# A change to a kernel

A Trainium2 kernel in Tile for eight cores. Each change is traced through the code before it is run; then its result is given, and at the end why.

## The inputs

From the reference program:

~~~python
D_MODEL = 1024
BATCH = 1
SEQ = 256
DEPTH = 2
HEAD_DIM = 64
NORM_EPS = 1e-6
NEG = -1e30
N_EVEN = (DEPTH + 1) // 2
N_ODD = DEPTH // 2
A_HEADS = 8
A_PATTERNS = ((128, 1), (512, 4), (2048, 16))
A_WIDTH = A_HEADS * HEAD_DIM
B_HEADS = 8
B_Q_LORA = D_MODEL // 4
B_KV_LORA = D_MODEL // 8
B_NOPE = HEAD_DIM
B_ROPE = HEAD_DIM // 2
B_V = HEAD_DIM
B_QBLOCK = 128
ROPE_THETA = 10000.0
B_WIDTH = B_HEADS * B_V
IN_E_WIDTH = 3 * A_WIDTH + B_Q_LORA + B_KV_LORA + B_ROPE
MIX_E_WIDTH = A_WIDTH + B_WIDTH
C_HEADS = D_MODEL // HEAD_DIM
C_WIDTH = C_HEADS * HEAD_DIM
GRID_W = 64
NA_ROWS = 8
NA_COLS = 16
NA_KEY_COLS = 2 * NA_COLS
D_FF = ((8 * D_MODEL // 3 + 255) // 256) * 256
N_EXPERTS = 8
TOP_K = 2
D_FF_EXPERT = 7 * D_MODEL // 2
kernel_name = "hybrid_dilated_mla_natten_moe_encoder"
_drawn_inputs = setup_float32
def setup_float32(seed: int = 0) -> dict:
    key = jax.random.key(0)
    keys = iter(jax.random.split(key, 32))
    f32 = jnp.float32
    def normal(shape, fan_in):
        return jax.random.normal(next(keys), shape, f32) * (fan_in ** -0.5)
    def gain(shape):
        return 1.0 + 0.05 * jax.random.normal(next(keys), shape, f32)
    return {
        "x": jax.random.normal(next(keys), (BATCH, SEQ, D_MODEL), f32),
        "ln_mix_e": gain((N_EVEN, D_MODEL)),
        "w_in_e": normal((N_EVEN, D_MODEL, IN_E_WIDTH), D_MODEL),
        "mla_q_norm": gain((N_EVEN, B_Q_LORA)),
        "mla_w_uq": normal((N_EVEN, B_Q_LORA, B_HEADS * (B_NOPE + B_ROPE)), B_Q_LORA),
        "mla_kv_norm": gain((N_EVEN, B_KV_LORA)),
        "mla_w_ukv": normal((N_EVEN, B_KV_LORA, B_HEADS * (B_NOPE + B_V)), B_KV_LORA),
        "w_out_e": normal((N_EVEN, MIX_E_WIDTH, D_MODEL), MIX_E_WIDTH),
        "ln_ffn_e": gain((N_EVEN, D_MODEL)),
        "ffn_w_gate": normal((N_EVEN, D_MODEL, D_FF), D_MODEL),
        "ffn_w_up": normal((N_EVEN, D_MODEL, D_FF), D_MODEL),
        "ffn_w_down": normal((N_EVEN, D_FF, D_MODEL), D_FF),
        "ln_mix_o": gain((N_ODD, D_MODEL)),
        "na_w_qkv": normal((N_ODD, D_MODEL, 3 * C_WIDTH), D_MODEL),
        "na_rpb": 0.1 * jax.random.normal(next(keys), (N_ODD, C_HEADS, 2 * NA_ROWS - 1, 2 * NA_COLS - 1), f32),
        "na_w_out": normal((N_ODD, C_WIDTH, D_MODEL), C_WIDTH),
        "ln_ffn_o": gain((N_ODD, D_MODEL)),
        "moe_router": normal((N_ODD, D_MODEL, N_EXPERTS), D_MODEL),
        "moe_w_gate": normal((N_ODD, N_EXPERTS, D_MODEL, D_FF_EXPERT), D_MODEL),
        "moe_w_up": normal((N_ODD, N_EXPERTS, D_MODEL, D_FF_EXPERT), D_MODEL),
        "moe_w_down": normal((N_ODD, N_EXPERTS, D_FF_EXPERT, D_MODEL), D_FF_EXPERT),
        "ln_final": gain((D_MODEL,)),
    }
def setup_float32(seed=0):
    import zlib
    import numpy as np
    out = dict(_drawn_inputs(seed))
    spreads = {}
    factors = {'mla_q_norm': 4.611,
     'mla_kv_norm': 3.174,
     'ln_mix_o': 4.27,
     'na_rpb': 3.966,
     'ln_ffn_o': 3.456}
    for name, (base, spread) in spreads.items():
        noise = np.random.default_rng([zlib.crc32(name.encode()), seed]).standard_normal(out[name].shape)
        drawn = base * np.exp(spread * noise) if base else spread * noise
        out[name] = __import__('jax').numpy.asarray(drawn.astype(out[name].dtype))
    for name, factor in factors.items():
        out[name] = (out[name] * factor).astype(out[name].dtype)
    return out
def setup_inputs():
    return {k: jnp.asarray(v).astype(jnp.bfloat16) for k, v in setup_float32(0).items()}
~~~

## The kernel

This version passes the check below.

~~~python
import math
import numpy as np
import ml_dtypes
import concourse.bass as bass
import concourse.tile as tile
from concourse import mybir
F32 = mybir.dt.float32
BF = mybir.dt.bfloat16
HF = mybir.dt.float16
AF = mybir.ActivationFunctionType
OP = mybir.AluOpType
AX = mybir.AxisListType
GROUPS = [list(range(8))]
EPS = 1e-6
ALL = ("core_a", "core_b", "hbm")
def input_shard_spec():
    return {
        "mla_w_uq": (None, None, ALL),
        "mla_w_ukv": (None, None, ALL),
        "w_out_e": (None, None, ALL),
        "ln_ffn_e": (None, ALL),
        "ffn_w_gate": (None, None, ALL),
        "ffn_w_up": (None, None, ALL),
        "ffn_w_down": (None, ALL, None),
        "ln_mix_o": (None, ALL),
        "na_rpb": (None, ALL, None, None),
        "na_w_out": (None, None, ALL),
        "ln_ffn_o": (None, ALL),
        "moe_router": (None, ALL, None),
        "moe_w_gate": (None, ALL, None, None),
        "moe_w_up": (None, ALL, None, None),
        "moe_w_down": (None, ALL, None, None),
        "ln_final": (ALL,),
    }
def _bf(a):
    return np.asarray(a, np.float32).astype(ml_dtypes.bfloat16)
def _tables():
    t = {}
    i = np.arange(256)
    dist = np.abs(i[:, None] - i[None, :]).astype(np.float64)
    cnt = (dist <= 64).astype(np.float64) + (dist % 4 == 0) + (dist % 16 == 0)
    hi = np.zeros((8, 128, 2, 2, 256), ml_dtypes.bfloat16)
    for h in range(8):
        slope = 2.0 ** (-(h + 1))
        b = np.where(cnt > 0, -slope * dist + np.log(np.maximum(cnt, 1)), -1e30)
        bh = _bf(b)
        bl = _bf(np.where(cnt > 0, b - bh.astype(np.float64), 0.0))
        hi[h, :, 0] = bh.reshape(2, 128, 256).transpose(1, 0, 2)
        hi[h, :, 1] = bl.reshape(2, 128, 256).transpose(1, 0, 2)
    t["bias_a"] = hi
    f = 10000.0 ** (-np.arange(16) / 16.0)
    ang = i[None, :] * f[:, None]
    cos = np.concatenate([np.cos(ang)] * 2, 0)
    sin = np.concatenate([np.sin(ang)] * 2, 0)
    t["rope"] = np.concatenate([cos, sin], 0).astype(np.float32)
    eye = np.eye(128)
    rev = np.zeros((128, 128))
    for a in range(2):
        for c in range(64):
            rev[a * 64 + 63 - c, a * 64 + c] = 1.0
    dup = np.zeros((128, 64))
    for a in range(2):
        for b in range(2):
            dup[a * 32 + np.arange(32), b * 32 + np.arange(32)] = 1.0
    tri = np.triu(np.ones((128, 128)), 1)
    c = np.arange(64)
    st = np.clip(c - 8, 0, 48)
    ok = (c[None] >= st[:, None]) & (c[None] < st[:, None] + 16)
    mask = np.tile(np.where(ok[::-1], 0.0, -1e30), (2, 1))
    t["idb"] = _bf(np.concatenate([eye, dup], 1))
    t["cbf"] = _bf(np.concatenate([rev, tri, mask], 1))
    oh = np.zeros((8, 128, 2, 8), np.float32)
    for e in range(8):
        oh[e, :, :, e] = 1
    t["onehot"] = oh
    return t
def kernel(tc, ins, outs):
    from contextlib import ExitStack
    nc = tc.nc
    V, S, T, G, SP = nc.vector, nc.scalar, nc.tensor, nc.gpsimd, nc.sync
    tb = {k: nc.inline_tensor(v, name="tbl_" + k) for k, v in _tables().items()}
    pid = SP.partition_id()
    es = ExitStack()
    es.enter_context(tc.manual_schedule(engines={mybir.EngineType.PE, mybir.EngineType.Activation, mybir.EngineType.DVE, mybir.EngineType.Pool, mybir.EngineType.SP}))
    gup = es.enter_context(tc.tile_pool(name="gu", bufs=1))
    cst = es.enter_context(tc.tile_pool(name="cst", bufs=1))
    psm = es.enter_context(tc.psum_pool(name="psm", bufs=1))
    def bank(tag, shape=(128, 2, 256), dt=F32):
        return psm.tile(list(shape), dt, tag=tag, bufs={"mm": 4, "tr": 2, "y": 2}[tag], name=tag)
    gme = cst.tile([128, 8], BF, name="gme")
    G.dma_start(out=gme[:], in_=ins["ln_mix_e"][0].rearrange("(k p) -> p k", p=128))
    wz = cst.tile([128, 256], BF, name="wz")
    V.memset(wz[:], 0.0)
    zt = cst.tile([1, 2], F32, name="zt")
    G.memset(zt[:], 0.0)
    nhalf = cst.tile([128, 4], F32, name="nhalf")
    G.memset(nhalf[:], -0.5)
    onesf = cst.tile([128, 128], F32, name="onesf")
    V.memset(onesf[:], 1.0)
    ones = cst.tile([128, 128], BF, name="ones")
    V.memset(ones[:], 1.0)
    REP, REA = ("repeat", "R p f -> S p R f"), ("rearrange", "R p S f -> S p R f")
    RES = ("repeat", "R (q r) f -> S (R q) r f")
    class Exchange:
        def __init__(self, dsts):
            self.dsts = dsts
            self.ctx = tc.collective(replica_groups=GROUPS, shared_outs=dsts, sems=len(dsts))
            self.cc = self.ctx.__enter__()
        def send(self, j, src, how=REP):
            inc = self.cc.remote_dma_broadcast_einops(self.dsts[j], src, remote_sem=self.cc.sems[j], **{how[0]: how[1]}, **({"sizes": {"r": 8}} if how is RES else {}))
            return lambda: self.cc.wait_inc(self.cc.sems[j], inc, acquire=[self.dsts[j]])
        def close(self):
            self.ctx.__exit__(None, None, None)
    def fill(p, n, cols=256):
        o = p[:, 0:cols] if len(p.shape) == 2 else p[:, 0, 0:cols]
        for _ in range(n):
            T.matmul(o, wz[:, 0:128], wz[:, 0:cols], start=True, stop=True)
    trs = ExitStack()
    tr = trs.enter_context(tc.tile_pool(name="trunk", bufs=1))
    s1s = ExitStack()
    s1 = s1s.enter_context(tc.tile_pool(name="s1", bufs=1))
    xn = tr.tile([128, 2, 1024], BF, tag="A4", bufs=5, name="xn")
    idb = cst.tile([128, 192], BF, name="idb")
    S.dma_start(out=idb[:], in_=tb["idb"][:, :])
    for t in range(2):
        SP.dma_start(out=xn[:, t, :], in_=ins["x"][0, t * 128:(t + 1) * 128, :])
    S.activation(zt[:, 1:2], zt[:, 0:1], AF.Exp)
    ident = idb[:, 0:128]
    w_in = ins["w_in_e"]
    win_v = w_in[0].rearrange("(k p) f -> p k f", p=128)
    wl = cst.tile([128, 8, 416], BF, tag="wl", bufs=1, name="wl")
    for hf in range(2):
        SP.dma_start(out=wl[:, 4 * hf:4 * hf + 4, :], in_=win_v[:, 4 * hf:4 * hf + 4, 1536:1952])
    wqk = s1.tile([128, 8, 128], BF, name="wqk")
    wv = s1.tile([128, 8, 64], BF, name="wv")
    SP.dma_start(out=wqk[:, :, 0:64], in_=win_v[:, :, bass.ds(pid * 64, 64)])
    SP.dma_start(out=wqk[:, :, 64:128], in_=win_v[:, :, bass.ds(pid * 64 + 512, 64)])
    wuq = s1.tile([128, 2, 96], BF, name="wuq")
    wukv = s1.tile([128, 128], BF, name="wukv")
    gqk = cst.tile([128, 3], BF, name="gqk")
    G.dma_start(out=gqk[:, 0:2], in_=ins["mla_q_norm"][0].rearrange("(p k) -> p k", k=2))
    G.dma_start(out=gqk[:, 2:3], in_=ins["mla_kv_norm"][0].rearrange("(p k) -> p k", k=1))
    G.dma_start(out=wuq[:], in_=ins["mla_w_uq"][0].rearrange("(p k) f -> p k f", k=2))
    G.dma_start(out=wukv[:], in_=ins["mla_w_ukv"][0])
    rope = s1.tile([128, 512], F32, name="rope")
    G.dma_start(out=rope[0:64, 256:512], in_=tb["rope"][:, :])
    G.dma_start(out=rope[64:128, 0:256], in_=tb["rope"][:, :])
    G.memset(rope[0:64, 0:256], 1.0)
    iotac = cst.tile([128, 256], BF, name="iotac")
    G.iota(iotac[:], [[1, 256]], base=0, channel_multiplier=0, allow_small_or_imprecise_dtypes=True)
    SP.dma_start(out=wv[:], in_=win_v[:, :, bass.ds(pid * 64 + 1024, 64)])
    ba = s1.tile([128, 2, 2, 256], BF, name="ba")
    SP.dma_start(out=ba[:], in_=tb["bias_a"][bass.ds(pid, 1)].rearrange("o p a t k -> (o p) a t k"))
    xs = s1.tile([128, 2, 128], BF, name="xs")
    SP.dma_start(out=xs[:], in_=ins["x"][0].rearrange("(t p) d -> p t d", p=128)[:, :, bass.ds(pid * 128, 128)])
    gains = cst.tile([128, 3], BF, name="gains")
    for j, n in enumerate(("ln_ffn_e", "ln_mix_o", "ln_ffn_o")):
        SP.dma_start(out=gains[:, j:j + 1], in_=ins[n][0].rearrange("(p k) -> p k", k=1))
    cb = tr.tile([128, 320], BF, name="cb")
    wo = tr.tile([128, 8, 128], BF, name="wo")
    for half in (1, 0):
        SP.dma_start(out=wo[64 - half * 64:128 - half * 64], in_=ins["w_out_e"][0, half * 512:half * 512 + 512, :].rearrange("(p r) f -> p r f", p=64))
    wgu = cst.tile([128, 8, 896], BF, tag="ffw", bufs=1, name="wgu")
    wg, wu = wgu[:, :, 0:352], wgu[:, :, 352:704]
    for w, n in ((wg, "ffn_w_gate"), (wu, "ffn_w_up")):
        for hf in range(2):
            SP.dma_start(out=w[:, 4 * hf:4 * hf + 4, :], in_=ins[n][0].rearrange("(r p) f -> p r f", p=128)[:, 4 * hf:4 * hf + 4, :])
    wd = tr.tile([128, 3, 1024], BF, name="wd")
    SP.dma_start(out=wd[:, 0:2, :], in_=ins["ffn_w_down"][0, 0:256, :].rearrange("(k p) f -> p k f", p=128))
    SP.dma_start(out=wd[0:96, 2, :], in_=ins["ffn_w_down"][0, 256:352, :])
    wc = tr.tile([128, 8, 384], BF, name="wc")
    wqkv_v = ins["na_w_qkv"][0].rearrange("(r p) f -> p r f", p=128)
    for j in range(3):
        SP.dma_start(out=wc[:, :, j * 128:(j + 1) * 128], in_=wqkv_v[:, :, bass.ds(pid * 128 + 1024 * j, 128)])
    bcr = tr.tile([128, 2, 6, 64], BF, name="bcr")
    rp = ins["na_rpb"][0]
    for a in range(2):
        for hh in range(2):
            src = bass.AP(tensor=rp.tensor, offset=hh * 465 + (5 - a) * 31 - 48, ap=[[1, 64], [31, 6], [1, 64]])
            SP.dma_start(out=bcr[a * 64:a * 64 + 64, hh, :, :], in_=src)
    SP.dma_start(out=cb[:], in_=tb["cbf"][:, :])
    rev, maskc = cb[:, 0:128], cb[:, 256:320].unsqueeze(1).broadcast_to([128, 4, 64])
    wno = tr.tile([128, 8, 128], BF, name="wno")
    SP.dma_start(out=wno[:], in_=ins["na_w_out"][0].rearrange("(p r) f -> p r f", p=128))
    wr = cst.tile([128, 8], BF, name="wr")
    SP.dma_start(out=wr[:], in_=ins["moe_router"][0])
    oneh = cst.tile([128, 2, 8], F32, name="oneh")
    SP.dma_start(out=oneh[:], in_=tb["onehot"][bass.ds(pid, 1)].rearrange("o p t e -> (o p) t e"))
    gfin = cst.tile([128, 128], BF, name="gfin")
    SP.dma_start(out=gfin[:], in_=ins["ln_final"][:].partition_broadcast(128))
    WE, WB = 2688, 672
    mgE = gup.tile([128, 8, WE], BF, name="mgE")
    muE = gup.tile([128, 8, WE], BF, name="muE")
    mgv = ins["moe_w_gate"][0, 0].rearrange("(r p) f -> p r f", p=128)
    muv = ins["moe_w_up"][0, 0].rearrange("(r p) f -> p r f", p=128)
    chunks = [(dst, v, c * WB, WB, k) for c in range(WE // WB) for dst, v in ((mgE, mgv), (muE, muv)) for k in range(8)]
    chunks += [(None, muv, WE, 3584 - WE, k) for k in range(8)]
    guL1 = []
    gate_t = {d: cst.tile([1, 2], d, name=f"gate{j}") for j, d in enumerate((F32, HF, BF))}
    def stream(n, after=None):
        if after is not None:
            SP.dma_start(out=gate_t[after.dtype][:], in_=after)
        for _ in range(min(n, len(chunks))):
            dst, v, c, w, k = chunks.pop(0)
            if dst is None:
                if not guL1:
                    guL1.append(cst.tile([128, 8, 3584 - WE], BF, tag="ffw", bufs=1, name="guL1"))
                dst, d0 = guL1[0], 0
            else:
                d0 = c
            SP.dma_start(out=dst[:, k, d0:d0 + w], in_=v[:, k, c:c + w])
    stream(5)
    gme_f = cst.tile([128, 8], F32, name="gme_f")
    V.tensor_copy(gme_f[:], gme[:])
    identf = cst.tile([128, 128], F32, name="identf")
    idh = cst.tile([128, 128], HF, name="idh")
    V.tensor_copy(identf[:], ident)
    V.tensor_copy(idh[:], ident)
    ssx = s1.tile([128, 2], F32, name="ssx")
    hTh = cst.tile([128, 8, 256], HF, tag="of", bufs=1, name="hTh")
    hTl = cst.tile([128, 8, 256], HF, tag="GS", bufs=1, name="hTl")
    wkr = s1.tile([128, 8, 64], BF, name="wkr")
    pkv, pkr = bank("y"), bank("y")
    fill(pkv, 14)
    junk = tr.tile([128, 2, 1024], BF, tag="A4", bufs=5, name="junk")
    def square(t):
        S.activation(junk[:, t, :], xn[:, t, :], AF.Square, accum_out=ssx[:, t:t + 1])
    def tp(k):
        pt = bank("tr" if k % 2 == 0 else "mm", (128, 256), BF)
        for t in range(2):
            T.transpose(pt[:, t * 128:(t + 1) * 128], xn[:, t, k * 128:(k + 1) * 128], ident)
        S.activation(hTh[:, k, :], pt[:], AF.Copy, scale=gme_f[:, k:k + 1])
        V.scalar_tensor_tensor(hTl[:, k, :], pt[:], gme_f[:, k:k + 1], hTh[:, k, :], OP.mult, OP.subtract)
    def mm2(out, w, k):
        T.matmul(out, w, hTh[:, k, :], start=(k == 0), stop=False)
        T.matmul(out, w, hTl[:, k, :], start=False, stop=(k == 7))
    square(0)
    for k in range(4):
        tp(k)
    pq0, pq1 = bank("mm"), bank("mm")
    for k in range(8):
        mm2(pkv[:, 0, :], wl[:, k, 256:384], k)
        mm2(pq0[:, 0, :], wl[:, k, 0:256:2], k)
        if k < 4:
            tp(k + 4)
    square(1)
    G.tensor_copy(wkr[:, :, 0:32], wl[:, :, 384:416])
    G.tensor_scalar(wkr[:, :, 32:48], wl[:, :, 400:416], -1.0, None, OP.mult)
    G.tensor_copy(wkr[:, :, 48:64], wl[:, :, 384:400])
    gqk_f = cst.tile([128, 3], F32, name="gqk_f")
    V.tensor_copy(gqk_f[:], gqk[:])
    dupf = s1.tile([64, 64], F32, name="dupf")
    V.tensor_copy(dupf[:], idb[0:64, 128:192])
    wuqf = s1.tile([128, 2, 128], F32, name="wuqf")
    wukvf = s1.tile([128, 128], F32, name="wukvf")
    V.tensor_scalar(wukvf[:], wukv[:], gqk_f[:, 2:3], None, OP.mult)
    def fold_wuq(m):
        V.tensor_scalar(wuqf[:, m, 0:96], wuq[:, m, :], gqk_f[:, m:m + 1], None, OP.mult)
        V.tensor_scalar(wuqf[:, m, 96:112], wuq[:, m, 80:96], gqk_f[:, m:m + 1], -1.0, OP.mult, OP.mult)
        V.tensor_scalar(wuqf[:, m, 112:128], wuq[:, m, 64:80], gqk_f[:, m:m + 1], None, OP.mult)
    kvlat = s1.tile([128, 256], F32, name="kvlat")
    sqk = s1.tile([128, 256], F32, name="sqk")
    qlat = s1.tile([128, 2, 256], F32, name="qlat")
    sqq = s1.tile([128, 2, 256], F32, name="sqq")
    S.activation(sqk[:], pkv[:, 0, :], AF.Square)
    rsx = s1.tile([128, 2], F32, name="rsx")
    V.tensor_scalar(rsx[:], ssx[:], 1.0 / 1024, EPS, OP.mult, OP.add)
    G.tensor_tensor(rsx[:], rsx[:], nhalf[:, 0:2], OP.pow)
    V.tensor_copy(kvlat[:], pkv[:, 0, :])
    S.activation(sqq[:, 0, :], pq0[:, 0, :], AF.Square)
    V.tensor_copy(qlat[:, 0, :], pq0[:, 0, :])
    fold_wuq(0)
    pss = bank("tr", (128, 512))
    for k in range(8):
        mm2(pq1[:, 0, :], wl[:, k, 1:256:2], k)
        if k == 5:
            for t in range(2):
                T.matmul(pss[:, t:t + 1], sqk[:, t * 128:(t + 1) * 128], onesf[:, 0:1], start=True, stop=True)
    S.activation(sqq[:, 1, :], pq1[:, 0, :], AF.Square)
    r2 = s1.tile([128, 2], F32, name="r2")
    V.tensor_tensor(r2[:], rsx[:], rsx[:], OP.mult)
    def factor(name, ss_ap, n):
        f = s1.tile([128, 2], F32, name=name)
        V.scalar_tensor_tensor(f[:], ss_ap, 1.0 / n, r2[:], OP.mult, OP.mult)
        V.tensor_scalar(f[:], f[:], EPS, None, OP.add)
        G.tensor_tensor(f[:], f[:], nhalf[:, 0:2], OP.pow)
        return f
    def diag(name, col, pool):
        dg = pool.tile([128, 2, 128], F32, tag="bdg", bufs=1, name=name + "dg")
        for t in range(2):
            V.tensor_scalar(dg[:, t, :], identf[:], col[:, t:t + 1], None, OP.mult)
        return dg
    def bcast(dg, out):
        for t in range(2):
            T.matmul(out[:, t * 128:(t + 1) * 128], onesf[:], dg[:, t, :], start=True, stop=True)
    fk = factor("fk", pss[:, 0:2], 128)
    dgx = s1.tile([128, 2, 128], F32, name="dgx")
    for t in range(2):
        V.tensor_scalar(dgx[:, t, :], identf[:], rsx[:, t:t + 1], None, OP.mult)
    fold_wuq(1)
    V.tensor_copy(qlat[:, 1, :], pq1[:, 0, :])
    V.tensor_tensor(fk[:], fk[:], rsx[:], OP.mult)
    dgk = diag("fk", fk, s1)
    for k in range(8):
        mm2(pkr[0:64, 0, :], wkr[:, k, :], k)
        if k == 5:
            for t in range(2):
                for m in range(2):
                    T.matmul(pss[:, 4 + t:5 + t], sqq[:, m, t * 128:(t + 1) * 128], onesf[:, 0:1], start=(m == 0), stop=(m == 1))
    fq = factor("fq", pss[:, 4:6], 256)
    kcs = s1.tile([64, 256], F32, name="kcs")
    V.tensor_tensor(kcs[:], pkr[0:64, 0, :], rope[0:64, 256:512], OP.mult)
    prb = bank("y", (128, 512))
    rbx = s1.tile([128, 2, 256], F32, name="rbx")
    kB = s1.tile([128, 256], F32, name="kB")
    qB = s1.tile([128, 256], F32, name="qB")
    qA = s1.tile([64, 256], HF, name="qA")
    kA = s1.tile([64, 256], HF, name="kA")
    bcast(dgx, prb)
    bcast(dgk, prb[:, 256:512])
    S.copy(rbx[:], prb[:].rearrange("p (a t) -> p a t", a=2))
    pk = bank("mm", (128, 512))
    pq = bank("mm", (128, 512))
    T.matmul(pk[0:64, 0:256], wukvf[:, 0:64], kvlat[:], start=True, stop=True)
    T.matmul(pk[64:128, 0:256], dupf[:], kcs[:], start=True, stop=True, tile_position=(0, 64))
    for m in range(2):
        T.matmul(pq[:, 0:256], wuqf[:, m, :], qlat[:, m, :], start=(m == 0), stop=(m == 1))
    V.tensor_tensor(kB[0:64, :], pk[0:64, 0:256], rbx[0:64, 1, :], OP.mult)
    V.tensor_tensor(kB[64:128, :], pk[64:128, 0:256], rbx[64:128, 0, :], OP.mult)
    V.tensor_tensor(qB[:], pq[:, 0:256], rope[:, 0:256], OP.mult)
    class Head:
        def __init__(self, name, ps, dt, pool, v_of, sc_ap=None, PPT=None, lo=0):
            self.lo, self.pT = lo, {}
            self.ps, self.dt, self.v_of, self.sc_ap = ps, dt, v_of, sc_ap
            self.mx = pool.tile([128, 8], F32, name=name + "mx")
            self.dg = pool.tile([128, 2, 128], dt, name=name + "dg")
            self.P, self.PT = PPT if PPT else [pool.tile([128, 2, 256], dt, name=name + x) for x in ("P", "PT")]
        def max(self, t):
            mx = self.mx
            if self.sc_ap is None:
                V.reduce_max(mx[:, 2 + t:3 + t], self.ps[t][:, 0:256], axis=AX.X, negate=True)
            else:
                V.reduce_max(mx[:, t:t + 1], self.ps[t][:, 0:256], axis=AX.X)
                V.tensor_tensor(mx[:, 2 + t:3 + t], mx[:, t:t + 1], self.sc_ap[:, 2 + t:3 + t], OP.mult)
        def exp(self, t):
            mx = self.mx
            S.activation(self.P[:, t, :], self.ps[t][:, 0:256], AF.Exp, bias=mx[:, 2 + t:3 + t],
                         scale=1.0 if self.sc_ap is None else self.sc_ap[:, t:t + 1], accum_out=mx[:, 4 + t:5 + t])
        def diag(self, t, eng=V):
            V.reciprocal(self.mx[:, 6 + t:7 + t], self.mx[:, 4 + t:5 + t])
            eng.tensor_scalar(self.dg[:, t, :], identf[:] if self.dt == F32 else idh[:], self.mx[:, 6 + t:7 + t], None, OP.mult)
        def pt(self, t):
            self.pT[t] = bank(("tr", "mm")[t], (128, 512))
            for kt in range(2):
                T.matmul(self.pT[t][:, kt * 128:(kt + 1) * 128], self.P[:, t, kt * 128:(kt + 1) * 128], self.dg[:, t, :], start=True, stop=True)
        def ev(self, t, eng):
            (V.tensor_copy if eng is V else S.copy)(self.PT[:, t, :], self.pT[t][:, 0:256])
        def pv(self, t):
            if t == 0:
                self.po = bank("y", (128, 512))
            for kt in range(2):
                T.matmul(self.po[self.lo:self.lo + 64, t * 128:(t + 1) * 128], self.v_of(kt), self.PT[:, t, kt * 128:(kt + 1) * 128],
                         start=(kt == 0), stop=(kt == 1), tile_position=(0, self.lo))
    def A4(name, p=128):
        return tr.tile([p, 8, 256], HF, tag="A4", bufs=5, name=name)
    oLall, oall, x1all = A4("oLall", 64), A4("oall"), A4("x1all")
    ssall1, ssall2 = [tr.tile([128, 9, 2], F32, name=f"ssall{i}") for i in (1, 2)]
    for a in (ssall1, ssall2):
        G.memset(a[:, 8, :], EPS)
    ex1 = Exchange([oLall[:], oall[0:64], oall[64:128], x1all[:], ssall1[:, 0:8]])
    vB = s1.tile([128, 2, 64], F32, name="vB")
    vA = s1.tile([128, 2, 64], HF, name="vA")
    scq = s1.tile([128, 4], F32, name="scq")
    big = cst.tile([128, 2, 2, 256], F32, tag="wl", bufs=1, name="big")
    oh = tr.tile([128, 256], HF, name="oh")
    ol = tr.tile([64, 256], HF, name="ol")
    V.scalar_tensor_tensor(scq[:, 0:2], fq[:], 96 ** -0.5, rsx[:], OP.mult, OP.mult)
    V.scalar_tensor_tensor(scq[:, 2:4], fq[:], -(96 ** -0.5), rsx[:], OP.mult, OP.mult)
    pqk = bank("y")
    def qk_proj(ks):
        for k in ks:
            T.matmul(pqk[:, 0, :], wqk[:, k, :], hTh[:, k, :], start=(k == 0), stop=(k == 7))
    def scoresA(t, ps):
        T.matmul(ps[:, 0:256], qA[:, t * 128:(t + 1) * 128], kA[:], start=True, stop=False)
        T.matmul(ps[:, 0:256], ident, ba[:, 0, t, :], start=False, stop=False)
        T.matmul(ps[:, 0:256], ident, ba[:, 1, t, :], start=False, stop=True)
    qk_proj(range(8))
    psB = [bank("mm", (128, 512)) for _ in range(2)]
    for t in range(2):
        T.matmul(psB[t][:, 0:256], qB[:, t * 128:(t + 1) * 128], kB[:], start=True, stop=True)
    B = Head("B", psB, F32, s1, lambda kt: vB[:, kt, :], scq, (big[:, 0], big[:, 1]))
    V.scalar_tensor_tensor(qA[:], pqk[0:64, 0, :], 0.125, rbx[0:64, 0, :], OP.mult, OP.mult)
    B.max(0)
    V.tensor_tensor(kA[:], pqk[64:128, 0, :], rbx[64:128, 0, :], OP.mult)
    B.exp(0)
    B.max(1)
    B.exp(1)
    pva = bank("y", (128, 512))
    for t in range(2):
        T.matmul(pva[:, 128 + t * 64:192 + t * 64], kvlat[:, t * 128:(t + 1) * 128], wukvf[:, 64:128], start=True, stop=True)
    psA = [bank("mm", (128, 512)) for _ in range(2)]
    for t in range(2):
        scoresA(t, psA[t])
    A = Head("A", psA, HF, s1, lambda kt: vA[:, kt, :], lo=64)
    B.diag(0)
    A.max(0)
    for t in range(2):
        S.activation(vB[:, t, :], pva[:, 128 + t * 64:192 + t * 64], AF.Copy, scale=fk[:, t:t + 1])
    B.pt(0)
    A.exp(0)
    A.max(1)
    B.diag(1)
    B.ev(0, V)
    for t in range(2):
        for k in range(8):
            T.matmul(pva[:, t * 64:(t + 1) * 64], hTh[:, k, t * 128:(t + 1) * 128], wv[:, k, :], start=(k == 0), stop=(k == 7))
    B.pt(1)
    A.exp(1)
    for t in range(2):
        S.activation(vA[:, t, :], pva[:, t * 64:(t + 1) * 64], AF.Copy, scale=rsx[:, t:t + 1])
    A.diag(0)
    B.ev(1, S)
    A.pt(0)
    A.diag(1)
    B.pv(0)
    A.ev(0, V)
    A.pt(1)
    B.pv(1)
    A.ev(1, V)
    A.pv(0)
    S.copy(oh[0:64, :], B.po[0:64, 0:256])
    A.pv(1)
    V.tensor_tensor(ol[:], B.po[0:64, 0:256], oh[0:64, :], OP.subtract)
    S.copy(oh[64:128, :], A.po[64:128, 0:256])
    stream(5, oh[64:65, 0:2])
    xsT = tr.tile([128, 256], F32, name="xsT")
    pxs = bank("tr", (128, 2, 128), BF)
    for t in range(2):
        T.transpose(pxs[:, t, :], xs[:, t, :], ident)
    V.tensor_copy(xsT[:], pxs[:].rearrange("p t c -> p (t c)"))
    s1s.close()
    s2 = trs.enter_context(tc.tile_pool(name="s2", bufs=1, reuse_waits="tile"))
    gains_f = cst.tile([128, 3], F32, name="gains_f")
    V.tensor_copy(gains_f[:], gains[:])
    wr_f = cst.tile([128, 8], F32, name="wr_f")
    V.tensor_scalar(wr_f[:], wr[:], gains_f[:, 2:3], None, OP.mult)
    xsg = s2.tile([128, 256], F32, name="xsg")
    V.tensor_scalar(xsg[:], xsT[:], gains_f[:, 0:1], None, OP.mult)
    for w in (ex1.send(1, oh[0:64], RES), ex1.send(0, ol[:], RES), ex1.send(2, oh[64:128], RES)):
        w()
    biasc = s2.tile([128, 2, 2, 256], BF, name="biasc")
    for hh in range(2):
        for t in range(2):
            V.tensor_tensor(biasc[:, hh, t, :].rearrange("p (j c) -> p j c", j=4), bcr[:, hh, 2 - 2 * t:6 - 2 * t], maskc, OP.add)
    px = bank("mm", (128, 512))
    fill(px, 14)
    for k in range(8):
        T.matmul(px[:, 0:256], wo[0:64, k, :], oLall[:, k, :], start=(k == 0), stop=False)
    for k in range(8):
        T.matmul(px[:, 0:256], wo[:, k, :], oall[:, k, :], start=False, stop=(k == 7))
    def residual_norm(name, psum_ap, resid, gidx, newres, residg, ex, j0, ssall):
        g = gains_f[:, gidx:gidx + 1]
        xg = s2.tile([128, 256], HF, name=name + "xg")
        V.scalar_tensor_tensor(xg[:], psum_ap, g, residg[:], OP.mult, OP.add)
        V.tensor_tensor(newres[:], psum_ap, resid[:], OP.add)
        hl = len(ex.dsts) - j0 == 3
        waits = [ex.send(j0, xg[:])]
        if hl:
            xgl = s2.tile([128, 256], HF, name=name + "xgl")
            V.scalar_tensor_tensor(xgl[:], newres[:], g, xg[:], OP.mult, OP.subtract)
            waits.append(ex.send(j0 + 1, xgl[:]))
        sq = s2.tile([128, 256], F32, name=name + "sq")
        S.activation(sq[:], newres[:], AF.Square, scale=1.0 / 32)
        pss = bank("tr", (128, 512))
        fill(pss, 10)
        for t in range(2):
            T.matmul(pss[:, t:t + 1], sq[:, t * 128:(t + 1) * 128], onesf[:, 0:1], start=True, stop=True)
        ssr = s2.tile([128, 2], F32, name=name + "ssr")
        V.tensor_copy(ssr[:], pss[:, 0:2])
        waits.append(ex.send(len(ex.dsts) - 1, ssr[:]))
        if hl:
            stream(20, xgl[0:1, 0:2])
        else:
            stream(24, sq[0:1, 0:2])
        rc = s2.tile([128, 2], F32, name=name + "rc")
        newg = s2.tile([128, 256], F32, name=name + "newg")
        V.tensor_scalar(newg[:], newres[:], gains_f[:, gidx + 1:gidx + 2], None, OP.mult)
        for w in waits:
            w()
        V.tensor_reduce(rc[:], ssall[:].rearrange("p r t -> p t r"), AX.X, OP.add)
        G.tensor_tensor(rc[:], rc[:], nhalf[:, 0:2], OP.pow)
        ex.close()
        return rc, newg
    x1 = tr.tile([128, 256], F32, name="x1")
    ss1, x1g = residual_norm("n1", px[:, 0:256], xsT, 0, x1, xsg, ex1, 3, ssall1)
    ffs = [(0, 128), (128, 128), (256, 96)]
    aT = s2.tile([128, 3, 256], HF, name="aT")
    rb1 = s2.tile([128, 2, 256], F32, name="rb1")
    ps = [[bank(t, (128, 512)) for t in tt] for tt in (("y", "y"), ("mm", "mm"), ("mm", "mm"))]
    fill(ps[0][0], 9)
    dg1 = diag("n1", ss1, s2)
    def ffn_mm(j, half):
        f0, fn = ffs[j]
        w = (wg, wu)[half]
        for k in range(8):
            T.matmul(ps[j][half][0:fn, 0:256], w[:, k, f0:f0 + fn], x1all[:, k, :], start=(k == 0), stop=(k == 7))
    gc, W = [[s2.tile([128, 256], F32, name=f"ff{n}{j}") for j in range(3)] for n in ("g", "w")]
    def ffn_w(j):
        fn = ffs[j][1]
        S.copy(gc[j][0:fn, :], ps[j][0][0:fn, 0:256])
        V.tensor_tensor(W[j][0:fn, :], gc[j][0:fn, :], ps[j][1][0:fn, 0:256], OP.mult)
    def ffn_g(j):
        fn = ffs[j][1]
        V.tensor_tensor(gc[j][0:fn, :], gc[j][0:fn, :], rb1[0:fn, 0, :], OP.mult)
        S.activation(gc[j][0:fn, :], gc[j][0:fn, :], AF.Tanh, scale=0.5)
    def ffn_r(j, eng):
        fn = ffs[j][1]
        eng.tensor_tensor(W[j][0:fn, :], W[j][0:fn, :], rb1[0:fn, 1, :], OP.mult)
    def ffn_a(j):
        fn = ffs[j][1]
        V.scalar_tensor_tensor(aT[0:fn, j, :], gc[j][0:fn, :], 1.0, W[j][0:fn, :], OP.add, OP.mult)
    yr = A4("yr")
    yp = A4("yp")
    x2h, x2l = A4("x2h"), A4("x2l")
    ex2 = Exchange([yr[:], x2h[:], x2l[:], ssall2[:, 0:8]])
    ffn_mm(0, 0)
    ffn_mm(0, 1)
    ffn_w(0)
    prb1 = bank("tr", (128, 512))
    bcast(dg1, prb1)
    V.tensor_copy(rb1[:, 0, :], prb1[:, 0:256])
    S.activation(rb1[:, 1, :], prb1[:, 0:256], AF.Square, scale=0.5 ** 0.5)
    ffn_g(0)
    ffn_r(0, G)
    ffn_mm(1, 0)
    ffn_mm(1, 1)
    ffn_w(1)
    ffn_g(1)
    ffn_r(1, G)
    ffn_mm(2, 0)
    ffn_mm(2, 1)
    ffn_a(0)
    ffn_a(1)
    ffn_w(2)
    ffn_g(2)
    ffn_r(2, V)
    ffn_a(2)
    pys = [bank(t) for t in ("y", "y", "tr", "mm")]
    def down(sp, js, zero=False):
        if zero:
            T.matmul(pys[sp][:], wz[:, 0:128], wz[:].unsqueeze(1).to_broadcast([128, 2, 256]), start=True, stop=False)
        for h in range(2):
            s = 2 * sp + h
            for j in js:
                fn = ffs[j][1]
                T.matmul(pys[sp][:, h, :], wd[0:fn, j, s * 128:(s + 1) * 128], aT[0:fn, j, :],
                         start=(not zero and len(js) == 3 and j == 0), stop=(j == 2 and (h == 1 or len(js) == 3)))
    def yp_out(sp):
        (V.tensor_copy if sp % 2 == 0 else S.copy)(yp[:, 2 * sp:2 * sp + 2, :], pys[sp][:])
    down(0, (0, 1), True)
    down(1, (0, 1), True)
    down(0, (2,))
    down(1, (2,))
    yp_out(0)
    yp_out(1)
    for sp in (2, 3):
        down(sp, (0, 1, 2))
        yp_out(sp)
    stream(4, yp[0:1, 7, 0:2])
    ex2.send(0, yp[:], REA)()
    p = bank("mm", (128, 512))
    fill(p, 16)
    for k in range(8):
        T.matmul(p[:, 0:256], idh[:], yr[:, k, :], start=(k == 0), stop=(k == 7))
    x2 = s2.tile([128, 256], F32, name="x2")
    ss2, x2g = residual_norm("n2", p[:, 0:256], x1, 1, x2, x1g, ex2, 1, ssall2)
    qC = s2.tile([128, 256], F32, name="qC")
    kC = s2.tile([128, 256], F32, name="kC")
    pv2, pC = bank("mm"), {0: bank("mm", (128, 512)), 1: bank("mm", (128, 512))}
    fill(pv2, 9)
    dg2 = diag("n2", ss2, s2)
    for j in (1, 0):
        for k in range(8):
            T.matmul(pC[j][:, 0:256], wc[:, k, j * 128:(j + 1) * 128], x2h[:, k, :], start=(k == 0), stop=False)
    def qk_lo(j):
        for k in range(8):
            T.matmul(pC[j][:, 0:256], wc[:, k, j * 128:(j + 1) * 128], x2l[:, k, :], start=False, stop=(k == 7))
    def vC_proj(t):
        for k in range(8):
            T.matmul(pv2[:, t, 0:128], x2h[:, k, t * 128:(t + 1) * 128], wc[:, k, 256:384], start=(k == 0), stop=(k == 7))
    rb2 = s2.tile([128, 256], F32, name="rb2")
    prb2 = bank("tr", (128, 512))
    qk_lo(1)
    bcast(dg2, prb2)
    S.copy(rb2[:], prb2[:, 0:256])
    qk_lo(0)
    V.tensor_tensor(kC[:], pC[1][:, 0:256], rb2[:], OP.mult)
    V.scalar_tensor_tensor(qC[:], pC[0][:, 0:256], 0.125, rb2[:], OP.mult, OP.mult)
    vC = s2.tile([128, 2, 128], HF, name="vC")
    oC = s2.tile([128, 256], HF, name="oC")
    psC = [[bank("y", (128, 512)) for _ in range(2)], [bank("tr", (128, 512)), bank("mm", (128, 512))]]
    for t in range(2):
        for hh in range(2):
            T.matmul(psC[hh][t][:, 0:256], rev, biasc[:, hh, t, :], start=True, stop=False)
    for t in range(2):
        for hh in range(2):
            lo = hh * 64
            T.matmul(psC[hh][t][:, 0:256], qC[lo:lo + 64, t * 128:(t + 1) * 128], kC[lo:lo + 64, :], start=False, stop=True)
    vC_proj(0)
    vC_proj(1)
    H = [Head(f"C{hh}", psC[hh], HF, s2, lambda kt, lo=hh * 64: vC[:, kt, lo:lo + 64], lo=hh * 64) for hh in range(2)]
    w2 = pC[0]
    oCall = A4("oCall")
    lgall = s2.tile([128, 9, 18], F32, name="lgall")
    G.memset(lgall[:, 8, :], 0.0)
    G.memset(lgall[:, 8, 8:18:9], EPS)
    x3all = cst.tile([128, 8, 2, 128], BF, tag="x3all", bufs=1, name="x3all")
    ex3 = Exchange([oCall[:], lgall[:, 0:8], x3all[:].rearrange("p r t d -> p r (t d)")])
    order = ((0, 0), (1, 0), (0, 1), (1, 1))
    for hh, t in order:
        H[hh].max(t)
        H[hh].exp(t)
    fill(w2, 4)
    H[0].diag(0)
    H[1].diag(0, G)
    H[0].diag(1)
    H[1].diag(1)
    for t in range(2):
        S.activation(vC[:, t, :], pv2[:, t, 0:128], AF.Copy, scale=ss2[:, t:t + 1])
    for hh, t in ((0, 0), (0, 1), (1, 0), (1, 1)):
        H[hh].pt(t)
        H[hh].ev(t, (V, S)[hh])
        if t == 0:
            fill(w2, 1)
    for hh, t in ((0, 0), (0, 1), (1, 0), (1, 1)):
        H[hh].pv(t)
    S.copy(oC[0:64, :], H[0].po[0:64, 0:256])
    V.tensor_copy(oC[64:128, :], H[1].po[64:128, 0:256])
    stream(7, oC[64:65, 0:2])
    ex3.send(0, oC[:], RES)()
    p = bank("mm", (128, 512))
    fill(p, 16)
    for k in range(8):
        T.matmul(p[:, 0:256], wno[:, k, :], oCall[:, k, :], start=(k == 0), stop=(k == 7))
    x3 = cst.tile([128, 256], F32, name="x3")
    V.tensor_tensor(x3[:], p[:, 0:256], x2[:], OP.add)
    xg3 = s2.tile([128, 256], BF, name="xg3")
    sq3 = s2.tile([128, 256], F32, name="sq3")
    S.activation(sq3[:], x3[:], AF.Square, scale=1.0 / 32)
    V.scalar_tensor_tensor(xg3[:], p[:, 0:256], gains_f[:, 2:3], x2g[:], OP.mult, OP.add)
    pl = bank("tr", (128, 512))
    for t in range(2):
        T.matmul(pl[:, t * 9:t * 9 + 8], x3[:, t * 128:(t + 1) * 128], wr_f[:], start=True, stop=True)
    for t in range(2):
        T.matmul(pl[:, t * 9 + 8:t * 9 + 9], sq3[:, t * 128:(t + 1) * 128], onesf[:, 0:1], start=True, stop=True)
    lg = s2.tile([128, 18], F32, name="lg")
    V.tensor_copy(lg[:], pl[:, 0:18])
    lg_sent = ex3.send(1, lg[:])
    stream(99, lg[0:1, 0:2])
    pt = bank("y", (128, 2, 128), BF)
    for t in range(2):
        T.transpose(pt[:, t, :], xg3[:, t * 128:(t + 1) * 128], ident)
    xg3n = s2.tile([128, 256], BF, name="xg3n")
    S.copy(xg3n[:], pt[:].rearrange("p t c -> p (t c)"))
    for w in (lg_sent, ex3.send(2, xg3n[:])):
        w()
    ex3.close()
    L = cst.tile([128, 2, 9], F32, name="L")
    V.tensor_reduce(L[:].rearrange("p t e -> p (t e)"), lgall[:].rearrange("p r f -> p f r"), AX.X, OP.add)
    r3 = cst.tile([128, 2], F32, name="r3")
    G.tensor_tensor(r3[:], L[:, :, 8], nhalf[:, 0:2], OP.pow)
    mx8 = cst.tile([128, 2, 8], F32, name="mx8")
    own = cst.tile([128, 2], F32, name="own")
    for t in range(2):
        V.max(mx8[:, t, :], L[:, t, 0:8])
    tmp8 = s2.tile([128, 2, 8], F32, name="tmp8")
    V.tensor_tensor(tmp8[:], L[:, :, 0:8], oneh[:], OP.mult)
    V.tensor_reduce(own[:], tmp8[:], AX.X, OP.add)
    selb = s2.tile([128, 2], BF, name="selb")
    V.tensor_tensor(selb[:], own[:], mx8[:, :, 1], OP.is_ge)
    sel = cst.tile([128, 2], F32, name="sel")
    V.tensor_tensor(sel[:], own[:], mx8[:, :, 1], OP.is_ge)
    tri, iota = cb[:, 128:256], iotac
    pp = bank("tr", (128, 512))
    fill(pp, 12)
    T.matmul(pp[:, 0:2], tri, selb[:], start=True, stop=False)
    T.matmul(pp[:, 1:2], ones[:], selb[:, 0:1], start=False, stop=True)
    pos = cst.tile([128, 2], F32, name="pos")
    V.tensor_copy(pos[:], pp[:, 0:2])
    selr = cst.tile([128, 2], F32, name="selr")
    V.tensor_tensor(selr[:], sel[:], r3[:], OP.mult)
    Pr = cst.tile([128, 2, 256], HF, tag="Pr", bufs=1, name="Pr")
    NM = 92
    for t in range(2):
        V.tensor_scalar(Pr[:, t, 0:NM], iota[:, 0:NM], pos[:, t:t + 1], selr[:, t:t + 1], OP.is_equal, OP.mult)
    hg = cst.tile([128, 8, NM], BF, name="hg")
    for r4 in range(2):
        p = bank("mm", (128, 4, 128))
        if r4 == 0:
            fill(bank("y"), 4)
        for h in range(4):
            for t in range(2):
                T.matmul(p[:, h, 0:NM], x3all[:, 4 * r4 + h, t, :], Pr[:, t, 0:NM], start=(t == 0), stop=(t == 1))
        (V.tensor_copy if r4 == 0 else S.copy)(hg[:, 4 * r4:4 * r4 + 4, :], p[:, :, 0:NM])
    cnti = cst.tile([1, 1], mybir.dt.int32, name="cnti")
    PASS = [(0, NM), (NM, 128 - NM), (128, 128)]
    selA = cst.tile([128, 2, 8], F32, name="selA")
    selAb = cst.tile([128, 2, 8], BF, name="selAb")
    posA = cst.tile([128, 2, 8], F32, name="posA")
    elA = cst.tile([128, 2, 9], F32, name="elA")
    den = cst.tile([128, 2], F32, name="den")
    gateA = cst.tile([128, 2, 8], F32, name="gateA")
    Pg = cst.tile([128, 2, 8, NM], HF, tag="of", bufs=1, name="Pg")
    GS = cst.tile([NM, 2, 8, 128], HF, tag="GS", bufs=1, name="GS")
    def all_sel(t):
        for d in (selA, selAb):
            V.tensor_scalar(d[:, t, :], L[:, t, 0:8], mx8[:, t, 1:2], None, OP.is_ge)
    def all_pos():
        pa = bank("tr", (128, 512))
        sb = selAb[:].rearrange("p t e -> p (t e)")
        T.matmul(pa[:, 0:16], tric[:], sb, start=True, stop=False)
        T.matmul(pa[:, 8:16], ones[:], selAb[:, 0, :], start=False, stop=True)
        T.matmul(pa[:, 16:24], ones[:], selAb[:, 0, :], start=True, stop=False)
        T.matmul(pa[:, 16:24], ones[:], selAb[:, 1, :], start=False, stop=True)
        V.tensor_copy(posA[:].rearrange("p t e -> p (t e)"), pa[:, 0:16])
        V.tensor_reduce(cnti[:], pa[0:1, 16:24], AX.X, OP.max)
    def all_gaps(t):
        V.tensor_scalar(elA[:, t, 0:8], L[:, t, 0:8], mx8[:, t, 0:1], r3[:, t:t + 1], OP.subtract, OP.mult)
        V.tensor_scalar(elA[:, t, 8:9], mx8[:, t, 1:2], mx8[:, t, 0:1], r3[:, t:t + 1], OP.subtract, OP.mult)
        V.tensor_scalar(elA[:, t, :], elA[:, t, :], 0.0, None, OP.min)
        S.activation(elA[:, t, :], elA[:, t, :], AF.Exp)
    def all_gates():
        V.tensor_scalar(den[:], elA[:, :, 8], 1.0, None, OP.add)
        V.reciprocal(den[:], den[:])
        for t in range(2):
            V.scalar_tensor_tensor(gateA[:, t, :], elA[:, t, 0:8], den[:, t:t + 1], selA[:, t, :], OP.mult, OP.mult)
    def slot_gates(t, r):
        V.tensor_scalar(Pg[:, t, r, :], iotac[:, 0:NM], posA[:, t, r:r + 1], gateA[:, t, r:r + 1], OP.is_equal, OP.mult)
    def slot_major(t, r0):
        p = bank("tr", (128, 4, 128), HF)
        for r in range(4):
            T.transpose(p[0:NM, r, :], Pg[:, t, r0 + r, :], idh[:])
        S.copy(GS[:, t, r0:r0 + 4, :], p[0:NM])
    tric = cst.tile([128, 128], BF, name="tric")
    G.tensor_copy(tric[:], tri)
    pieces = {8: (lambda: all_sel(0), lambda: all_sel(1)), 10: (lambda: all_gaps(0),), 11: (all_pos, lambda: all_gaps(1)), 12: (all_gates,)}
    for q in range(8):
        t, r = q // 4, q % 4 * 2
        pieces[13 + q] = (lambda t=t, r=r: slot_gates(t, r), lambda t=t, r=r: slot_gates(t, r + 1))
    for q in range(4):
        pieces[17 + 2 * q] = pieces.get(17 + 2 * q, ()) + (lambda q=q: slot_major(q // 2, q % 2 * 4),)
    def run_pieces(f):
        for fn in pieces.get(f, ()):
            fn()
    WL, NF, LAG, F1 = 3584 - WE, 28, 12, 6
    aM = cst.tile([128, NF, 128], BF, tag="wl", bufs=1, name="aM")
    late = {}
    def gate_up(f, h_of, n, a):
        p = bank("mm", (128, 2, 256))
        for half in range(2):
            for k in range(8):
                c = f * 128
                w = (mgE, muE)[half][:, k, c:c + 128] if c < WE else late["gu"][half][:, k, c - WE:c - WE + 128]
                T.matmul(p[:, half, 0:n], w, h_of(k), start=(k == 0), stop=(k == 7))
        th = cst.tile([128, 128], F32, name="th", bufs=2)
        S.activation(th[:, 0:n], p[:, 0, 0:n], AF.Tanh, scale=0.5)
        V.scalar_tensor_tensor(th[:, 0:n], th[:, 0:n], 1.0, p[:, 0, 0:n], OP.add, OP.mult)
        V.scalar_tensor_tensor(a[:, f, 0:n], th[:, 0:n], 0.5, p[:, 1, 0:n], OP.mult, OP.mult)
    for f in range(F1):
        gate_up(f, lambda k: hg[:, k, :], NM, aM)
        run_pieces(f)
    trs.close()
    mos = ExitStack()
    mo = mos.enter_context(tc.tile_pool(name="moe", bufs=1, reuse_waits="tile"))
    mdv = ins["moe_w_down"][0, 0].rearrange("(k p) d -> p k d", p=128)
    guL0 = mo.tile([128, 8, WL], BF, name="guL0")
    mdl = [mo.tile([128, 1024], BF, name=f"md{k}") for k in range(24, NF)]
    late["gu"] = [guL0, guL1[0]]
    md = [mo.tile([128, 1024], BF, name=f"md{k}") for k in range(24)] + mdl
    def load_gu(h, ks):
        for k in ks:
            SP.dma_start(out=late["gu"][h][:, k, :], in_=(mgv, muv)[h][:, k, WE:WE + WL])
    for k in range(9):
        SP.dma_start(out=md[k][:], in_=mdv[:, k, :])
    load_gu(0, range(8))
    for k in range(9, NF):
        SP.dma_start(out=md[k][:], in_=mdv[:, k, :])
    ysb = mo.tile([128, 1024], BF, tag="ysb", bufs=1, name="ysb")
    def expert_pass(h_of, n, a, f0, tag="tr"):
        yT = [bank("y", (128, 4, 128)) for _ in range(2)]
        for b in yT:
            T.matmul(b[:].rearrange("p (b a) t -> p b (a t)", b=2), wz[:, 0:128], wz[:].unsqueeze(1).to_broadcast([128, 2, 256]), start=True, stop=False)
        def down(f, ds=range(8)):
            for d in ds:
                T.matmul(yT[d // 4][:, d % 4, 0:n], md[f][:, d * 128:(d + 1) * 128], a[:, f, 0:n],
                         start=False, stop=(f == NF - 1 and d % 4 == 3))
        for f in range(f0, NF):
            gate_up(f, h_of, n, a)
            if f >= LAG:
                down(f - LAG)
            if f0:
                run_pieces(f)
        for f in range(NF - LAG, NF - 4):
            down(f)
        for hf in range(2):
            for f in range(NF - 4, NF):
                down(f, range(4 * hf, 4 * hf + 4))
        yTs = mo.tile([128, 8, 128], BF, tag="yTs", bufs=1, name="yTs")
        V.tensor_copy(yTs[:, 0:4, 0:n], yT[0][:, :, 0:n])
        S.copy(yTs[:, 4:8, 0:n], yT[1][:, :, 0:n])
        pn = [bank(tag, (128, 4, 128), BF) for _ in range(2)]
        for d in range(8):
            if d == 4:
                fill(bank("mm"), 4)
            T.transpose(pn[d // 4][0:n, d % 4, :], yTs[:, d, 0:n], ident)
        S.copy(ysb[0:n, 0:512], pn[0][0:n].rearrange("p d c -> p (d c)"))
        V.tensor_copy(ysb[0:n, 512:1024], pn[1][0:n].rearrange("p d c -> p (d c)"))
    zr = mo.tile([NM, 8, 128], BF, name="zr")
    oga = mo.tile([128, 2, 8, 128], BF, name="oga")
    ssa = mo.tile([128, 9, 2], F32, name="ssa")
    G.memset(ssa[:, 8, :], EPS)
    og = mo.tile([128, 2, 128], BF, name="og")
    ss4 = mo.tile([128, 2], F32, name="ss4")
    ex4 = Exchange([zr[:], oga[:, 0], ssa[:, 0:8], oga[:, 1]])
    expert_pass(lambda k: hg[:, k, :], NM, aM, F1)
    arrived = ex4.send(0, ysb[0:NM, :].rearrange("p (s f) -> p s f", s=8), REA)
    px4 = [bank("tr", (128, 512)) for _ in range(2)]
    for t in range(2):
        T.matmul(px4[t][:, 0:128], x3[:, t * 128:(t + 1) * 128], identf[:], start=True, stop=False)
    fill(bank("mm"), 7)
    arrived()
    def combine(lhs_of, rhs_of):
        for t in range(2):
            for r in range(8):
                T.matmul(px4[t][:, 0:128], lhs_of(t, r), rhs_of(t, r), start=False, stop=(r == 7))
    s4 = mo.tile([128, 2], F32, name="s4")
    of = cst.tile([128, 2, 8, 128], BF, tag="of", bufs=1, name="of")
    def finish_out(ex, j0, q0, q1):
        jk = mo.tile([128, 2, 128], F32, tag="jk", bufs=1, name="jk")
        for t, op in ((0, 0), (0, 1), (1, 1), (1, 0)):
            if op == 0:
                V.tensor_tensor(og[:, t, :], px4[t][:, 0:128], gfin[:], OP.mult)
            else:
                S.activation(jk[:, t, :], px4[t][:, 0:128], AF.Square, scale=1.0 / 32, accum_out=ss4[:, t:t + 1])
        ws = [ex.send(j0, og[:, 0, :]), ex.send(j0 + 1, ss4[:]), ex.send(j0 + 2, og[:, 1, :])]
        for w in ws:
            w()
        ex.close()
        V.tensor_reduce(s4[:], ssa[:].rearrange("p r t -> p t r"), AX.X, OP.add)
        G.tensor_tensor(s4[:], s4[:], nhalf[:, 0:2], OP.pow)
        V.tensor_scalar(of[:, 0], oga[:, 0], s4[:, 0:1], None, OP.mult)
        q0.dma_start(out=outs[0][0, 0:128, :], in_=of[:, 0].rearrange("p r d -> p (r d)"))
        V.tensor_scalar(of[:, 1, 0:5], oga[:, 1, 0:5], s4[:, 1:2], None, OP.mult)
        S.activation(of[:, 1, 5:8], oga[:, 1, 5:8], AF.Copy, scale=s4[:, 1:2])
        q1.dma_start(out=outs[0][0, 128:256, :], in_=of[:, 1].rearrange("p r d -> p (r d)"))
    combine(lambda t, r: GS[:, t, r, :], lambda t, r: zr[:, r, :])
    finish_out(ex4, 1, SP, S)
    cnt = nc.values_load(cnti[0:1, 0:1], engines=[mybir.EngineType.PE, mybir.EngineType.Activation, mybir.EngineType.DVE, mybir.EngineType.Pool], min_val=0, max_val=256)
    def overflow(j, hgx, zs, Po, sc, gate):
        s0, n = PASS[j]
        expert_pass(lambda k: hgx[:, k, s0 - NM:s0 - NM + n], n, aM, 0, "mm")
        pt = bank("mm", (128, 256), HF)
        for t in range(2):
            T.transpose(pt[0:n, t * 128:(t + 1) * 128], Po[:, t, s0:s0 + n], idh[:])
        V.tensor_copy(sc[0:n, :], pt[0:n, :])
        for t in range(2):
            for d in range(2):
                z = bank("mm", (128, 512))
                T.matmul(z[:], sc[0:n, t * 128:(t + 1) * 128], ysb[0:n, d * 512:(d + 1) * 512], start=True, stop=True)
                o, zv = zs[:, 4 * d:4 * d + 4, t, :], z[:].rearrange("p (s c) -> p s c", s=4)
                if j == 1:
                    V.tensor_scalar(o, zv, gate[:, t:t + 1], None, OP.mult)
                else:
                    V.scalar_tensor_tensor(o, zv, gate[:, t:t + 1], o, OP.mult, OP.add)
    with tc.If(cnt > PASS[1][0], preferred_fallthrough_block=False):
        hgx = cst.tile([128, 8, 256 - NM], BF, tag="GS", bufs=1, name="hgx")
        for t in range(2):
            V.tensor_scalar(Pr[:, t, NM:256], iotac[:, NM:256], pos[:, t:t + 1], selr[:, t:t + 1], OP.is_equal, OP.mult)
        for r in range(8):
            p = bank("mm", (128, 512))
            for t in range(2):
                T.matmul(p[:, 0:256 - NM], x3all[:, r, t, :], Pr[:, t, NM:256], start=(t == 0), stop=(t == 1))
            V.tensor_copy(hgx[:, r, :], p[:, 0:256 - NM])
        zs, Po = x3all, Pr
        sc = mo.tile([128, 256], BF, tag="jk", bufs=1, name="sc")
        gate = cst.tile([128, 2], F32, name="gate")
        own8 = cst.tile([128, 2, 8], F32, name="own8")
        V.tensor_tensor(own8[:], gateA[:], oneh[:], OP.mult)
        V.tensor_reduce(gate[:], own8[:], AX.X, OP.add)
        for t in range(2):
            V.tensor_scalar(Po[:, t, :], iotac[:], pos[:, t:t + 1], sel[:, t:t + 1], OP.is_equal, OP.mult)
        overflow(1, hgx, zs, Po, sc, gate)
        with tc.If(cnt > PASS[2][0], preferred_fallthrough_block=False):
            overflow(2, hgx, zs, Po, sc, gate)
        zrx = aM[:, 0:16, :].rearrange("p (t r) c -> p t r c", t=2)
        ex5 = Exchange([zrx[:, 0], zrx[:, 1]])
        for w in [ex5.send(t, zs[:, :, t, :], REA) for t in range(2)]:
            w()
        ex5.close()
        for t in range(2):
            V.tensor_copy(x3[:, t * 128:(t + 1) * 128], px4[t][:, 0:128])
            T.matmul(px4[t][:, 0:128], identf[:], x3[:, t * 128:(t + 1) * 128], start=True, stop=False)
        combine(lambda t, r: ident, lambda t, r: zrx[:, t, r, :])
        finish_out(Exchange([oga[:, 0], ssa[:, 0:8], oga[:, 1]]), 0, G, G)
    mos.close()
    es.close()
~~~

## The check

Each version is built for the chip and then run in the instruction-level simulator with its race detector on. The run must end, and the outputs must be finite and agree with the reference within bounds. A version can fail by a data race, a semaphore race, a deadlock, NaN or inf, wrong values, a read of memory that it has not written, or a refusal by the build. The simulator fills memory that was never written with NaN and refuses most reads of bytes that still belong to an earlier tile. Tile gives a tile its slot at its first write; tiles of one tag take their slots in the order in which the code first writes them, while other ready work may be reordered; a deadlock over slots is found when the kernel is built.

## Change 1, to the kernel above

~~~diff
--- before.py
+++ after.py
@@ -453,11 +453,10 @@
         for t in range(2):
             V.tensor_tensor(biasc[:, hh, t, :].rearrange("p (j c) -> p j c", j=4), bcr[:, hh, 2 - 2 * t:6 - 2 * t], maskc, OP.add)
     px = bank("mm", (128, 512))
-    fill(px, 14)
-    for k in range(8):
-        T.matmul(px[:, 0:256], wo[0:64, k, :], oLall[:, k, :], start=(k == 0), stop=False)
-    for k in range(8):
-        T.matmul(px[:, 0:256], wo[:, k, :], oall[:, k, :], start=False, stop=(k == 7))
+    fill(px, 8)
+    for j, (w, o) in enumerate(((wo[0:64], oall[0:64]), (wo[0:64], oLall[:]), (wo[64:128], oall[64:128]))):
+        for k in range(8):
+            T.matmul(px[:, 0:256], w[:, k, :], o[:, k, :], start=(j == 0 and k == 0), stop=(j == 2 and k == 7))
     def residual_norm(name, psum_ap, resid, gidx, newres, residg, ex, j0, ssall):
         g = gains_f[:, gidx:gidx + 1]
         xg = s2.tile([128, 256], HF, name=name + "xg")
~~~

### Trace

1. The single hunk has two parts.
 - `fill(px, 14)` becomes `fill(px, 8)`: dummy matmuls into `px`, tag "mm".
 - Two loops (8 matmuls on `wo[0:64]`/`oLall`, 8 on `wo`/`oall` over 128 partitions) become one loop of 24 matmuls, each contracting 64 partitions: j=0 `wo[0:64]`×`oall[0:64]`, j=1 `wo[0:64]`×`oLall[:]`, j=2 `wo[64:128]`×`oall[64:128]`. All write `px[:, 0:256]`. No tile, pool tag or semaphore is added.

2. Fill count. `fill` writes `px[:, 0:256]` from `wz` with `start=True, stop=True`, and its zeros are replaced by the first real start matmul. Six fewer dummies change only timing.

3. Names and slices. `w` and `o` are slices re-indexed as `w[:, k, :]` and `o[:, k, :]`; for k=0, 3, 7 the shapes are lhsT [64,128] and rhs [64,256]. `wo` is [128,8,128] and `oall` [128,8,256], so k=7 is in bounds. `oLall` has 64 partitions starting at 0, matching `wo[0:64]`. For j=2 both operands start at partition 64. The BF×HF mix is that of the removed lines. Later users of `w` and `j` bind their own, as `for w in waits` inside `residual_norm` does. Operands are legal.

4. Who writes the operands? `wo[0:64]` and `wo[64:128]` come from the two `w_out_e` DMAs (half=1 to partitions 0:64, half=0 to 64:128). `oall[0:64]` is dsts[1], `oLall` dsts[0], `oall[64:128]` dsts[2]. The unchanged loop `for w in (ex1.send(1, ...), ex1.send(0, ...), ex1.send(2, ...)): w()` issues all three sends and registers `wait_inc(..., acquire=[self.dsts[j]])` for each before the first matmul. Each group reads exactly an acquired region, so no operand is unwritten.

5. Is the sum the same? Old: wo_lo·oL + wo_lo·o_lo + wo_hi·o_hi. New: j=0 gives wo_lo·o_lo, j=1 wo_lo·oL, j=2 wo_hi·o_hi. Start is true only at j=0,k=0, and stop only at j=2,k=7. The output covers all 128 partitions and the same 256 columns throughout, so `first_mm` clears all four quadrants and the other 23 add. In strict order the value is unchanged.

6. Does the array run these in strict order? j=0 and j=1 contract partitions 0–63, hence rows 0–63 of the array. j=2 contracts 64–127, rows 64–127. The Trainium skill (TensorE) takes the row tile from where lhsT and rhs start in SBUF, and has matmuls on distinct row groups run concurrently, starting about 4 ns apart. The boundary is j=1,k=7 (rows 0–63) followed by j=2,k=0 (rows 64–127), adjacent on the PE queue.

7. What do the two write? Both write `px[:, 0:256]`: one bank, four quadrants, 256 fp32 columns. The Trainium skill (PSUM) says different row tiles may not access one bank at once, that software must synchronise them, and that two row tiles of one tiling mode in one bank × quadrant raise PSUM_COLLISION at four or more columns. Here both are 64-row tiles, with 256 columns.

8. Could something order the boundary? Both instructions are on TensorE, so Tile gives queue order only, which does not suffice across row tiles. The possible wait for `oall[64:128]` concerns arrival of data, not completion of j=1,k=7; if the data is already there it delays nothing. No drain lies between them. In-order completion does not separate their streaming intervals. Nothing printed closes this.

9. Did the old lines have the hazard? The `oLall` group used rows 0–63 and the next used `wo[:, k, :]`, rows 0–127, sharing row groups, so the second could not run beside the first. Elsewhere, the 64-row pairs `qC[lo:lo+64]`/`kC[lo:lo+64]` alternate row tiles but write separate `psC[hh][t]` tiles. The changed loop is thus the place where disjoint row tiles meet in one bank.

10. Remaining: after j=2,k=7 the DVE reads of `px` in `residual_norm` depend on all the matmuls of the tile; this holds. Bank count for "mm" is unchanged.

11. Weighing: arithmetic, operands, arrival and flags hold. The fault is at the j=1/j=2 boundary: two TensorE writes from disjoint row tiles into one PSUM bank with no completion wait between them. It is expected to be reported as a PSUM bank conflict; the remaining doubt is a late arrival of `oall[64:128]` separating them in time, or the checker modelling PE as serial.

Verdict before the run: it fails with a data race (chance of passing: 27 in 100).

### Result

The version failed with a data race.

~~~text
concourse.bass_interp.WorkerRaceCondition: Worker process crashed during simulation: 2 (exit code 1), 3 (exit code 1), 4 (exit code 1), 5 (exit code 1), 7 (exit code 1), 8 (exit code 1)
Worker 2 raised bass_rust.PsumBankConflict: PSUM bank conflict (core 1): PE WRITE(mm_559) and the earlier PE WRITE(mm_559) both use PSUM bank 5, partitions 0-31, and nothing orders them: the earlier instruction is PE instruction #342 and engine PE is only synchronized with PE instructions through #290. PSUM collision: two Tensor Engine matmuls from different row tiles (stationary operands at SBUF partitions 0 and 64, tiling mode 64x128) write the same PSUM bank quadrant (partitions 0-127 and 0-127) without ordering. The PE array runs different row tiles of one tiling mode concurrently; on trn2 [cut]
Prior Instruction I-583 :  PE Matmult out=[dt.float32@mm_559_set:[[512, 128], [1, 256]]] in=[dt.float16@oLall_410_set+1792:[[2048, 64], [1, 256]], dt.bfloat16@wo_161_set+896:[[1024, 64], [1, 128]]] start_tensor_calc=False stop_tensor_calc=False tile_size=(64, 128) tile_position=(0, 0) ldweights=False  layer=timed_kernel
Current Instruction I-584 :  PE Matmult wait:S[DMAHOSTGEN3_88]>=16 out=[dt.float32@mm_559_set:[[512, 128], [1, 256]]] in=[dt.float16@oall_411_set+131072:[[2048, 64], [1, 256]], dt.bfloat16@wo_161_set+65536:[[1024, 64], [1, 128]]] start_tensor_calc=False stop_tensor_calc=False tile_size=(64, 128) tile_position=(64, 0) ldweights=False  layer=timed_kernel
Prior Instruction Traceback:
File "kernel.py", line 459, in kernel
T.matmul(px[:, 0:256], w[:, k, :], o[:, k, :], start=(j == 0 and k == 0), stop=(j == 2 and k == 7))
~~~

## Trying a fix

Steps 6 to 8 found it: instruction 583 is j=1, k=7 on `oLall` and `wo` at partition 0, 584 is j=2, k=0 at partition 64, both writing `mm_559` in bank 5. The third group needs all 128 rows, with zeroed lower weights against double counting.

~~~diff
--- before.py
+++ after.py
@@ -159,6 +159,8 @@
     cb = tr.tile([128, 320], BF, name="cb")
     wo = tr.tile([128, 8, 128], BF, name="wo")
+    woh = tr.tile([128, 8, 128], BF, name="woh")
+    G.memset(woh[0:64, :, :], 0.0)
     for half in (1, 0):
-        SP.dma_start(out=wo[64 - half * 64:128 - half * 64], in_=ins["w_out_e"][0, half * 512:half * 512 + 512, :].rearrange("(p r) f -> p r f", p=64))
+        SP.dma_start(out=(woh, wo)[half][64 - half * 64:128 - half * 64], in_=ins["w_out_e"][0, half * 512:half * 512 + 512, :].rearrange("(p r) f -> p r f", p=64))
     wgu = cst.tile([128, 8, 896], BF, tag="ffw", bufs=1, name="wgu")
     wg, wu = wgu[:, :, 0:352], wgu[:, :, 352:704]
@@ -455,5 +457,5 @@
     px = bank("mm", (128, 512))
     fill(px, 8)
-    for j, (w, o) in enumerate(((wo[0:64], oall[0:64]), (wo[0:64], oLall[:]), (wo[64:128], oall[64:128]))):
+    for j, (w, o) in enumerate(((wo[0:64], oall[0:64]), (wo[0:64], oLall[:]), (woh[:], oall[:]))):
         for k in range(8):
             T.matmul(px[:, 0:256], w[:, k, :], o[:, k, :], start=(j == 0 and k == 0), stop=(j == 2 and k == 7))
~~~

The third group now spans rows 0 to 127, so the boundary is the passing kernel's own: a 64-row matmul, then a 128-row one. Zero weights cancel the finite `oall[0:64]`, already awaited, so the sum is unchanged. `woh` is written on all 128 partitions. Its 2048 bytes per partition are the main risk; a count of the trunk phase leaves several KiB, so a pass is likely. Chance of passing: 91 in 100.

The patched version passed the check.

The run confirms that the zero-padded `woh` group fits and passes; it was not run on a chip. This cures the fault: the j=1/j=2 boundary now shares rows 0–63, while the three-group order and `fill(px, 8)` stay. It gives up 2048 bytes per partition and the 64-row third group. The try's sentence that the third group "needs all 128 rows" is too strong: a separate PSUM tile for that group would also part the writes.

## Why change 1 failed

The rule is in the Trainium skill (PSUM): different row tiles may not write one bank quadrant at once, and software must synchronise them. Before the change, the second loop's `wo[:, k, :]` spanned the first loop's rows, so the two could not run side by side.

A run of the failing version on a chip would be expected to fail too: the skill measured two row tiles of one mode in one bank × quadrant raising error 1004 at four or more columns, and here there are 256. This kernel on a chip: not run.

The trace in hindsight. The forecast was right. Step 6 decided it by deriving row tiles from the start partitions; step 8 saw that a wait for `oall[64:128]` orders data arrival only. The result settles both doubts of step 11: that wait does not count as ordering, and the checker does not treat PE as serial. Step 9 says "The changed loop is thus the place where disjoint row tiles meet in one bank" after looking only at the old loops and the `qC`/`kC` pairs, but the printed code bears it out: `Head.pt` and `Head.pv` are full-height, and the other matmuls that contract fewer than 128 partitions, such as `wd[0:fn, j, ...]` with fn=96, start at partition 0.

To carry over. When a matmul group over all 128 partitions is split into 64-partition pieces that accumulate into one PSUM tile, check whether neighbouring pieces start at different SBUF partitions: on TensorE, queue order does not separate writes from different row tiles of one tiling mode into one bank quadrant.
